# A change to a kernel

A Trainium2 kernel in Tile. Each change is traced through the code before it is run; then its result is given, and at the end why.

## The inputs

From the reference program:

~~~python
D_MODEL = 1024
BATCH = 1
SEQ = 512
DEPTH = 2
MEM_LEN = 256
N_MIXERS = 3
HEAD_DIM = 64
N_MIX_HEADS = 12
MIX_WIDTH = N_MIX_HEADS * HEAD_DIM
N_MEM_HEADS = 4
MEM_WIDTH = N_MEM_HEADS * HEAD_DIM
OUT_WIDTH = MIX_WIDTH + MEM_WIDTH
Q_BLOCK = 128
MLA_Q_RANK = 256
MLA_KV_RANK = 128
MLA_NOPE_DIM = 64
MLA_ROPE_DIM = 32
MLA_QK_DIM = MLA_NOPE_DIM + MLA_ROPE_DIM
MLA_V_DIM = 64
ROPE_THETA = 10000.0
MOBA_BLOCK = 256
MOBA_TOPK = 3
D_FF = 2816
CONV_WIDTH = 3
EPS = 1e-6
POS_OFFSET_MAX = 1024
FOX_IN = 3 * MIX_WIDTH + N_MIX_HEADS + MEM_WIDTH
MLA_IN = MLA_Q_RANK + MLA_KV_RANK + MLA_ROPE_DIM + MEM_WIDTH
MOBA_IN = 3 * MIX_WIDTH + MEM_WIDTH
DEPTH_2 = 1
ATTN_WIDTH = D_MODEL // 2
N_Q_HEADS = ATTN_WIDTH // HEAD_DIM
N_KV_HEADS = N_Q_HEADS // 4
Q_PER_KV = N_Q_HEADS // N_KV_HEADS
WINDOW = 128
BLOCK = 128
CONV_CH = D_MODEL // 4
CONV_WIDTH_2 = 31
MEM_WIDTH_2 = D_MODEL // 4
N_MEM_HEADS_2 = MEM_WIDTH_2 // HEAD_DIM
MIX_WIDTH_2 = ATTN_WIDTH + CONV_CH + MEM_WIDTH_2
def setup_inputs(seed=0):
    out = dict(first_inputs(seed))
    for name, value in second_inputs(seed + 1).items():
        if name != "x":
            out[name + "_2"] = value
    return out
def setup_inputs(seed=0):
    import zlib
    import numpy as np
    out = dict(_drawn_inputs(seed))
    spreads = {}
    factors = {'mem_norm': 8.0,
     'mem_q_gain': 8.0,
     'mem_k_gain': 8.0,
     'fox_q_gain': 4.802,
     'fox_k_gain': 4.248,
     'mla_qa_norm': 8.0,
     'mla_kva_norm': 5.012,
     'mla_q_gain': 8.0,
     'mla_k_gain': 8.0,
     'ffn_conv_b': 5.217,
     'g_ffn1_2': 3.58,
     'g_mix_2': 3.976,
     'g_q_2': 8.0,
     'g_k_2': 8.0,
     'sinks_2': 200.0,
     'b_dw_2': 33.816,
     'g_conv_ln_2': 30.685,
     'b_conv_ln_2': 64.0,
     'g_mem_2': 8.0,
     'g_mq_2': 8.0,
     'g_mk_2': 8.0,
     'g_ffn2_2': 3.858}
    for name, (base, spread) in spreads.items():
        noise = np.random.default_rng([zlib.crc32(name.encode()), seed]).standard_normal(out[name].shape)
        drawn = base * np.exp(spread * noise) if base else spread * noise
        out[name] = jnp.asarray(drawn.astype(out[name].dtype))
    for name, factor in factors.items():
        out[name] = (out[name] * factor).astype(out[name].dtype)
    return out
~~~

## The kernel

This version passes the check below. Parts that the changes do not touch are left out, as marked.

~~~python
import concourse.bass as bass
import concourse.tile as tile
from concourse import mybir
F = mybir.dt.float32
R = mybir.dt.float32r
BF = mybir.dt.bfloat16
I32 = mybir.dt.int32
AF = mybir.ActivationFunctionType
ALU = mybir.AluOpType
AX = mybir.AxisListType
P = 128
S = 512
NT = S // P
D = 1024
KT = D // P
# ... lines 16 to 24 left out
for _n in ("norm_mix0", "norm_ffn0", "norm_mix1", "norm_ffn1", "mem_norm",
           "g_ffn1", "g_mix", "g_mem", "g_ffn2"):
    _pc(_n, KT)
# ... lines 28 to 46 left out
_cc("sel64", 2)
# ... lines 48 to 50 left out
NRES = sum(v[1] for v in _CCOLS.values())
# ... lines 52 to 56 left out
def setup(tc, k, a, pools):
    nc = tc.nc
    k.nc, k.tc, k.a = nc, tc, a
    k.cp, k.wp, k.ps = pools
    k.par = k.cp.tile([P, NPAR], F, name="par")
    k.con = k.cp.tile([P, NRES], F, name="con")
    xt = [k.cp.tile([P, 2, S], F, name=f"xT{i}") for i in range(KT // 2)]
    k.xT2, k.xT = xt, [xt[i // 2][:, i % 2] for i in range(KT)]
    k.xH = [k.cp.tile([P, S], R, name=f"xgH{i}") for i in range(KT)]
    k.xL = [k.cp.tile([P, S], R, name=f"xgL{i}") for i in range(KT)]
# ... lines 67 to 75 left out
    k.memv = k.cp.tile([P, 2, 2, 4, 64], R, name="memv")
    k.wn = 0
    k.pool_weights = False
    nc.scalar.dma_start(k.par, a["par"])
    nc.vector.memset(k.eps, EPS)
    nc.vector.memset(k.one, 1.0)
# ... lines 82 to 97 stand in the diff
    return k.par[:, o + j:o + j + (n or w)]
def con(k, name):
    o, w = _CCOLS[name]
    return k.con[:, o:o + w]
def phase_con(k, pool, name):
    o, w = _CCOLS[name]
    t = pool.tile([P, w], F, tag="c_" + name, name="c_" + name, bufs=1)
    k.nc.scalar.dma_start(t, k.a["con"][:, o:o + w])
    return t
def weights(k, ap, nk, w=P, pool=None):
    nc = k.nc
    k.wn += 1
    raw = k.wp.tile([P, 1024], F, tag="wraw", name=f"wr{k.wn}", bufs=3)
    n = nk * w
    if pool is None:
        wh = k.wp.tile([P, 1024], R, tag="wh", name=f"wh{k.wn}", bufs=2)
        wl = k.wp.tile([P, 1024], R, tag="wl", name=f"wl{k.wn}", bufs=2)
    else:
        wh = pool.tile([P, n], R, name=f"wh{k.wn}")
# ... lines 117 to 119 left out
    eng = nc.gpsimd if k.pool_weights else nc.vector
# ... lines 121 to 126 left out
def fm_steps(k, ps, chunks, xh, xl, n=S):
    nc = k.nc
    tot = sum(c[1] for c in chunks)
    kk = 0
    for ap, nk in chunks:
        wh, wl = weights(k, ap, nk)
        for j in range(nk):
            s, e = kk == 0, kk == tot - 1
            nc.tensor.matmul(ps[:, :n], wh[:, j], xh[kk], start=s, stop=False)
            nc.tensor.matmul(ps[:, :n], wh[:, j], xl[kk], start=False, stop=False)
            nc.tensor.matmul(ps[:, :n], wl[:, j], xh[kk], start=False, stop=e)
            kk += 1
            yield 0.65
def fm(k, ps, chunks, xh, xl, n=S):
    run(fm_steps(k, ps, chunks, xh, xl, n))
def run(steps):
    for _ in steps:
        pass
def chain(*streams):
    for s in streams:
        yield from s
def take(gen, cost):
    while cost > 0:
        c = next(gen, None)
        if c is None:
            return
        cost -= c
        yield c
def merge(*streams):
    live = [[0.0, w, g] for g, w in streams if g is not None]
    while live:
        cur = min(live, key=lambda s: s[0] / s[1])
        try:
            cur[0] += next(cur[2]) or 0.3
        except StopIteration:
            live.remove(cur)
def psum(k, tag, name, shape=(P, S), dt=F):
    bufs = {"acc": 2, "st": 1, "sc": 2, "tp": 2, "av": 1}[tag]
    return k.ps.tile(list(shape), dt, tag=tag, name=name, bufs=bufs)
def tmp(k, pool, nm, dt=F):
    return pool.tile([P, S], dt, tag="t", name=nm, bufs=k.tb)
def rsqrt(k, pool, out, ms, nm, shape):
    nc = k.nc
    if shape[-1] > 64:
        y, z = (tmp(k, pool, nm + c)[:, :shape[-1]] for c in "yz")
    else:
        y, z = (pool.tile(list(shape), F, tag=f"rs{c}{shape[-1]}", name=nm + c, bufs=2) for c in "yz")
    np_ = shape[0]
    nc.scalar.activation(y, ms, AF.Ln, bias=k.eps[:np_])
    nc.scalar.activation(y, y, AF.Exp, scale=-0.5)
    nc.vector.scalar_tensor_tensor(z, y, -0.5, y, op0=ALU.mult, op1=ALU.mult)
    nc.vector.scalar_tensor_tensor(z, ms, EPS, z, op0=ALU.add, op1=ALU.mult)
    nc.vector.scalar_tensor_tensor(out, z, 1.5, y, op0=ALU.add, op1=ALU.mult)
class Norm:
# ... lines 181 to 187 stand in the diff
        nc.vector.scalar_tensor_tensor(k.xL[i], k.xT[i], g, k.xH[i].bitcast(F),
                                       op0=ALU.mult, op1=ALU.subtract)
        if i == 0:
            nc.scalar.activation(self.ss, k.xT[i], AF.Square)
# ... lines 192 to 198 stand in the diff
        nc.tensor.matmul(ps, con(k, "ones1024"), self.ss, start=True, stop=True)
        rsqrt(k, pool, k.rbc, ps, self.nm, [P, S])
        if tok:
            pt = psum(k, "st", self.nm + "rt", (P, NT, P))
            for t in range(NT):
                nc.tensor.transpose(pt[:, t, :], k.rbc[:, t * P:(t + 1) * P], k.ident)
            nc.vector.tensor_copy(k.rT, pt[:, :, 0])
            nc.vector.tensor_mul(k.r2T, k.rT, k.rT)
def residual(k, pool, w, chunks_of, xh, xl, half, norm, out=None):
    nc = k.nc
    for f in range(KT):
        ps = psum(k, "acc", f"{w}o{f}")
        fm(k, ps, chunks_of(f), xh, xl)
        if half:
            nc.vector.scalar_tensor_tensor(k.xT[f], ps, 0.5, k.xT[f], op0=ALU.mult, op1=ALU.add)
        else:
            nc.vector.tensor_add(k.xT[f], ps, k.xT[f])
        if norm is not None:
            norm.feed(f, pool)
        if out is not None:
            nc.scalar.dma_start(out[:, f, :], k.xT[f])
class Output:
    def __init__(self, k, pool, nm, w, order, oh, ol, early):
        self.k, self.pool, self.nm, self.w, self.order = k, pool, nm, w, order
        self.oh, self.ol, self.early = oh, ol, early
    def part(self, f, lo, hi):
        k = self.k
        ps = psum(k, "acc", f"{self.nm}{lo}_{f}")
        ks = self.order[lo:hi]
        yield from fm_steps(k, ps, [(self.w[f, :, lo:hi], hi - lo)],
                            [self.oh[j] for j in ks], [self.ol[j] for j in ks])
        k.nc.vector.tensor_add(k.xT[f], ps, k.xT[f])
    def first(self):
        for f in range(KT):
            yield from self.part(f, 0, self.early)
            yield 0.1
    def second(self, norm):
        for f in range(KT):
            run(self.part(f, self.early, KT))
            if norm is not None:
                norm.feed(f, self.pool)
# ... lines 240 to 243 left out
def ffn_conv(k, pool, l, up, down, norm, mid=None):
# ... lines 245 to 247 left out
    for i in range(FT):
        cv = []
        for h in range(2):
            f = h * FT + i
            ps = psum(k, "acc", f"u{l}_{f}")
            fm(k, ps, [(up[f], KT)], k.xH, k.xL)
            u = tmp(k, pool, f"us{l}_{f}")
            nc.vector.tensor_mul(u, ps, k.rbc)
            c = tmp(k, pool, f"cv{l}_{f}")
            cw = lambda t: par(k, f"cw{l}", 3 * f + t, 1)
            nc.scalar.activation(c, u, AF.Identity, bias=par(k, f"cb{l}", f, 1), scale=cw(2))
            nc.vector.scalar_tensor_tensor(c[:, 1:], u[:, :S - 1], cw(1), c[:, 1:],
                                           op0=ALU.mult, op1=ALU.add)
            nc.vector.scalar_tensor_tensor(c[:, 2:], u[:, :S - 2], cw(0), c[:, 2:],
                                           op0=ALU.mult, op1=ALU.add)
            cv.append(c)
# ... lines 264 to 266 left out
    if mid is not None:
        mid()
    residual(k, pool, f"d{l}", down_chunks(down), hH, hL, False, norm)
def swiglu(k, pool, l, gate, up, down, norm, out=None, mid=None):
# ... lines 271 to 273 left out
    for i in range(FT):
        pg = psum(k, "acc", f"g{l}_{i}")
        fm(k, pg, [(gate[i], KT)], k.xH, k.xL)
        g = tmp(k, pool, f"gs{l}_{i}")
# ... lines 278 to 280 left out
        pu = psum(k, "acc", f"u{l}_{i}")
        fm(k, pu, [(up[i], KT)], k.xH, k.xL)
        c = tmp(k, pool, f"hc{l}_{i}")
        nc.vector.tensor_mul(c, pu, g)
        split(k, hH[i], hL[i], c)
    if mid is not None:
        mid()
    residual(k, pool, f"d{l}", down_chunks(down), hH, hL, True, norm, out)
def scores(k, sc, qh, ql, kh, kl, last=True):
    nc = k.nc
    nc.tensor.matmul(sc, qh, kh, start=True, stop=False)
    nc.tensor.matmul(sc, qh, kl, start=False, stop=False)
    nc.tensor.matmul(sc, ql, kh, start=False, stop=last)
def mask(k, sc, m):
    k.nc.tensor.matmul(sc, k.identb, m, start=False, stop=True)
def halves(k, pool, av, o, row, nm):
    nc = k.nc
    oth = 64 - row
    t = tmp(k, pool, nm)
    nc.scalar.copy(t[row:row + 64], av[oth:oth + 64])
    nc.vector.tensor_add(o[row:row + 64], av[row:row + 64], t[row:row + 64])
def pv(k, av, vt, ph, pl, spans):
    nc = k.nc
    for n, (j, lo, hi) in enumerate(spans):
        nc.tensor.matmul(av[:, lo:hi], vt(j), ph(j, lo, hi), start=n == 0, stop=False)
        nc.tensor.matmul(av[:, lo:hi], vt(j), pl(j, lo, hi), start=False,
                         stop=n == len(spans) - 1)
class Causal:
    FRONT, BACK = 2.6, 2.6
    def __init__(self, k, pool, nm, qk, vt, o, row, extra=None, scale=None, done=None):
        self.k, self.pool, self.nm, self.qk, self.vt = k, pool, nm, qk, vt
        self.o, self.row, self.extra, self.scale, self.done = o, row, extra, scale, done
    def e_at(self, i):
        return i * (i + 1) // 2 * P
    def front(self):
        k, pool, nm, nc = self.k, self.pool, self.nm, self.k.nc
        qh, ql, kh, kl = self.qk()
        scale = self.scale() if self.scale else None
        self.e = pool.tile([P, k.ew * P], F, tag="e", name=nm + "e", bufs=2)
        for i in range(NT):
            n = (i + 1) * P
            sl = slice(i * P, n)
            sc = psum(k, "sc", f"{nm}s{i}")
            scores(k, sc[:, :n], qh[:, sl], ql[:, sl], kh[:, :n], kl[:, :n], last=False)
            if self.extra is not None:
                self.extra(sc[:, :n], sl, n)
            mask(k, sc[:, sl], k.causb)
            yield 0.1 + 0.17 * n / P
            sm = pool.tile([P, 4], F, tag="sm", name=f"{nm}m{i}", bufs=4)
            e = self.e[:, self.e_at(i):self.e_at(i) + n]
            nc.vector.tensor_reduce(sm[:, 0:1], sc[:, :n], axis=AX.X, op=ALU.max, negate=True)
            if scale is None:
                nc.scalar.activation(e, sc[:, :n], AF.Exp, bias=sm[:, 0:1], accum_out=sm[:, 1:2])
            else:
                rr = scale(i)
                nc.vector.tensor_mul(sm[:, 2:3], sm[:, 0:1], rr)
                nc.scalar.activation(e, sc[:, :n], AF.Exp, bias=sm[:, 2:3], scale=rr,
# ... lines 338 to 344 stand in the diff
        for hf in range(2):
            pth = pool.tile([P, NT, 256], R, tag="pth", name=f"{nm}ph{hf}", bufs=2)
            ptl = pool.tile([P, NT, 256], R, tag="ptl", name=f"{nm}pl{hf}", bufs=2)
            for i in (2 * hf, 2 * hf + 1):
                ol = slice((i % 2) * P, (i % 2 + 1) * P)
# ... lines 350 to 365 left out
def token_stats(k, st, sq, sel, start=True, stop=True, rows=P):
    for t in range(NT):
        k.nc.tensor.matmul(st[:, t, :], sq[:rows, t * P:(t + 1) * P], sel, start=start, stop=stop)
def rr_small(k, pool, st, n, nm, out):
    nc = k.nc
    v = pool.tile([P, NT, n], F, tag=f"v{n}", name=nm + "v", bufs=2)
    nc.vector.tensor_tensor(v, st, k.r2T.unsqueeze(2).broadcast_to([P, NT, n]), op=ALU.mult)
    rsqrt(k, pool, out, v, nm, [P, NT, n])
    nc.vector.tensor_tensor(out, out, k.rT.unsqueeze(2).broadcast_to([P, NT, n]), op=ALU.mult)
def bc_rows(k, pool, rr, nm, groups):
    nc = k.nc
    ng = groups.stop - groups.start
    ex = tmp(k, pool, nm + "ex").rearrange("p (t g f) -> p t g f", t=NT, g=ng)
    nc.scalar.copy(ex, rr[:, :, groups].unsqueeze(3).broadcast_to([P, NT, ng, P // ng]))
    ps = psum(k, "st", nm + "bc")
# ... lines 381 to 389 left out
        wh, wl = weights(k, ap, nk, ncol)
        for t, ps in enumerate(outs):
# ... lines 392 to 406 left out
def memory_kv(k, pool, m, memT, w_k, w_v, g, kn, v2, tiles):
    nc = k.nc
    xm, mh, ml = [], [], []
    while len(xm) < KT:
        i = len(xm)
        t = tiles(f"xm{m}_{i}", F)
        n = t.shape[1]
        nc.sync.dma_start(t, memT[:, i:i + n])
        th, tl = tiles(f"mh{m}_{i}", R), tiles(f"ml{m}_{i}", R)
        for j in range(n):
# ... lines 417 to 424 stand in the diff
        gi = par(k, g, i, 1)
        nc.scalar.activation(mh[i], xm[i], AF.Copy, scale=gi)
        nc.vector.scalar_tensor_tensor(ml[i], xm[i], gi, mh[i].bitcast(F),
                                       op0=ALU.mult, op1=ALU.subtract)
        if i == 0:
            nc.scalar.activation(ss, xm[i], AF.Square)
        else:
            q = tmp(k, pool, f"msq{m}_{i}")[:, :ML]
            nc.scalar.activation(q, xm[i], AF.Square)
            nc.gpsimd.tensor_add(ss, ss, q)
        yield 0.1
    ps = psum(k, "st", f"mms{m}")
    nc.tensor.matmul(ps[:, :ML], con(k, "ones1024"), ss, start=True, stop=True)
    rm = pool.tile([P, ML], F, tag="mrm", name=f"mr{m}", bufs=1)
    rsqrt(k, pool, rm, ps[:, :ML], f"mr{m}", [P, ML])
    yield 0.5
    pt = psum(k, "st", f"mrt{m}", (P, 2, P))
    for t in range(2):
        nc.tensor.transpose(pt[:, t, :], rm[:, t * P:(t + 1) * P], k.ident)
    rt = pool.tile([P, 2], F, tag="mrt", name=f"mrts{m}", bufs=1)
    nc.vector.tensor_copy(rt, pt[:, :, 0])
    yield 0.2
    for t in range(2):
        pk = psum(k, "acc", f"mk{m}_{t}")
        for c in fm_steps(k, pk, [(w_k[t], KT)], mh, ml, n=ML):
            yield c / 2
        u = tmp(k, pool, f"mu{m}_{t}")[:, :ML]
        nc.vector.tensor_mul(u, pk[:, :ML], rm)
        q = tmp(k, pool, f"muq{m}_{t}")[:, :ML]
        nc.scalar.activation(q, u, AF.Square)
        yield 0.2
        p2 = psum(k, "st", f"mks{m}_{t}")
        nc.tensor.matmul(p2[:, :ML], blk, q, start=True, stop=True)
        rk = tmp(k, pool, f"mrk{m}_{t}")[:, :ML]
        rsqrt(k, pool, rk, p2[:, :ML], f"mrk{m}_{t}", [P, ML])
        nc.vector.tensor_mul(kn[:, t], u, rk)
        yield 0.5
    pv_ = psum(k, "acc", f"mv{m}", (P, 2, 256))
    for c in v_tokens(k, mh, ml, [(w_v[:, 0:4], 4), (w_v[:, 4:8], 4)],
                      [pv_[:, t] for t in range(2)], 256, share=2):
        yield c
    for t in range(2):
        vs = tmp(k, pool, f"mvs{m}_{t}")[:, :256]
        nc.scalar.activation(vs, pv_[:, t], AF.Copy, scale=rt[:, t:t + 1])
        v_split(k, pool, vs, v2[:, t], 2, f"mv{m}_{t}")
        yield 0.1
def gain_pair(k, pool, a, b, scale, nm):
    g = pool.tile([P, 1], F, tag="gp" + nm, name="gp" + nm, bufs=1)
    k.nc.vector.scalar_tensor_tensor(g, par(k, a), scale, par(k, b), op0=ALU.mult, op1=ALU.mult)
    return g
def scaled_split(k, hi, lo, src, g):
    nc = k.nc
    nc.scalar.activation(hi, src, AF.Copy, scale=g)
    nc.vector.scalar_tensor_tensor(lo, src, g, hi.bitcast(F), op0=ALU.mult, op1=ALU.subtract)
def memory_keys(k, pool, l, kn, g, bufs=2):
    h = pool.tile([P, 2, ML], R, tag="kh", name=f"mkh{l}", bufs=bufs)
    lo = pool.tile([P, 2, ML], R, tag="kl", name=f"mkl{l}", bufs=bufs)
    scaled_split(k, h, lo, kn, g)
    return h, lo
class TwoBlock:
    FRONT, BACK = 2.0, 1.8
    def softmax(self, pairs, blocks, msk=None):
        k, pool, nm, nc = self.k, self.pool, self.nm, self.k.nc
# ... lines 488 to 490 left out
        for u, (rows, rr, sink) in enumerate(pairs):
            sm = pool.tile([P, 12], F, tag="sm2", name=f"{nm}m{u}", bufs=4)
            sc = psum(k, "sc", f"{nm}s{u}", (P, 2, 256))[:, :, :n]
            for h, (qh, ql, kh, kl) in enumerate(rows):
                scores(k, sc[:, h], qh, ql, kh, kl, last=msk is None)
                if msk is not None:
                    mask(k, sc[:, h], msk)
                yield 0.4
            m = sm[:, 2:4]
            nc.vector.tensor_reduce(sm[:, 0:2], sc, axis=AX.X, op=ALU.max, negate=True)
            nc.vector.tensor_mul(m, sm[:, 0:2], rr)
            if sink is not None:
                nc.vector.tensor_tensor(m, m, sink[1], op=ALU.min)
            for h in range(2):
                nc.scalar.activation(ev[:, 2 * u + h, :n], sc[:, h], AF.Exp, bias=m[:, h:h + 1],
                                     scale=rr[:, h:h + 1], accum_out=sm[:, 4 + h:5 + h])
            yield 0.1
            if sink is not None:
                nc.vector.tensor_add(sm[:, 6:8], m, sink[0])
                nc.scalar.activation(sm[:, 6:8], sm[:, 6:8], AF.Exp)
                nc.vector.tensor_add(sm[:, 4:6], sm[:, 4:6], sm[:, 6:8])
# ... lines 512 to 518 stand in the diff
        for u in range(2):
            tp = psum(k, "tp", f"{nm}t{u}", (P, 2, 2, P))
            for h in range(2):
                for b in range(blocks):
                    nc.tensor.transpose(tp[:, h, b, :], ev[:, 2 * u + h, b * P:(b + 1) * P], k.ident)
            yield 0.44
            hi, lo = dst(u)
            nc.scalar.copy(hi, tp[:, :, :blocks, :])
            nc.vector.tensor_sub(lo, tp[:, :, :blocks, :], hi)
class MemQueries:
    def __init__(self, k, pool, l, proj, tiles=None):
        self.k, self.pool, self.l, self.proj, self.qs = k, pool, l, proj, []
        self.tiles = tiles or (lambda t: [pool.tile([P, S], R, tag="q" + c, name=f"mq{c}{l}_{t}", bufs=2)
                                          for c in "hl"])
    def steps(self):
        k, pool, l, nc = self.k, self.pool, self.l, self.k.nc
        st = psum(k, "st", f"mst{l}", (P, NT, 4))
        for t in range(2):
            ps = psum(k, "acc", f"mq{l}_{t}")
            yield from self.proj(t, ps)
            qh, ql = self.tiles(t)
            sq = tmp(k, pool, f"mqs{l}_{t}")
            nc.scalar.activation(sq, ps, AF.Square)
            split(k, qh, ql, ps)
            yield 0.1
            for tt in range(NT):
                nc.tensor.matmul(st[:, tt, 2 * t:2 * t + 2], sq[:, tt * P:(tt + 1) * P],
                                 con(k, "sel64"), start=True, stop=True)
            self.qs.append((qh, ql))
            yield 0.9
        self.rr = pool.tile([P, NT, 4], F, tag="mrr", name=f"mrr{l}", bufs=1)
        rr_small(k, pool, st, 4, f"mrr{l}", self.rr)
class MemHalf(TwoBlock):
    def __init__(self, k, pool, l, t, hf, queries, keys, v2, oh, ol):
        self.k, self.pool, self.nm = k, pool, f"m{l}_{t}_{hf}"
        self.t, self.hf, self.queries, self.keys, self.v2, self.oh, self.ol = (
            t, hf, queries, keys, v2, oh, ol)
    def front(self):
        t, (qh, ql), (kh, kl), rr = self.t, self.queries.qs[self.t], self.keys, self.queries.rr
        i0 = 2 * self.hf
        pairs = []
        for h in range(2):
            r = slice(64 * h, 64 * h + 64)
            rows = [(qh[r, sl], ql[r, sl], kh[r, t], kl[r, t])
                    for sl in (slice(i * P, (i + 1) * P) for i in (i0, i0 + 1))]
            pairs.append((rows, rr[:, i0:i0 + 2, 2 * t + h], None))
        yield from self.softmax(pairs, 2)
    def back(self):
        k, pool, nm, nc, t = self.k, self.pool, self.nm, self.k.nc, self.t
        pth = pool.tile([P, 2, 2, 256], R, tag="pth", name=nm + "ph", bufs=2)
        ptl = pool.tile([P, 2, 2, 256], R, tag="ptl", name=nm + "pl", bufs=2)
        yield from self.turn(2, lambda u: [z[:, u].rearrange("p b (i q) -> p i b q", i=2)
# ... lines 571 to 578 left out
        x, y = tmp(k, pool, nm + "x")[:, :256], tmp(k, pool, nm + "y")[:, :256]
# ... lines 580 to 585 left out
def pipeline(jobs, background):
    for n in range(-1, len(jobs)):
        s = []
        if n >= 0:
            s.append((jobs[n].back(), jobs[n].BACK))
        if n + 1 < len(jobs):
            s.append((jobs[n + 1].front(), jobs[n + 1].FRONT))
        s += background.get(n, [])
        merge(*s)
def out_tiles(pool, l, n=KT):
# ... lines 596 to 599 left out
class Lazy:
    def __init__(self, pool, nm, bufs):
        self.pool, self.nm, self.bufs, self.t = pool, nm, bufs, {}
    def __setitem__(self, i, t):
        self.t[i] = t
    def __getitem__(self, i):
        if i not in self.t:
# ... lines 607 to 613 stand in the diff
    MV = pool.tile([P, 4, S], BF, name="foxmv")
    nc.gpsimd.memset(ST, 1.0)
    nc.gpsimd.memset(MV, 1.0)
    Vs = {}
    z = pool.tile([P, NT, NH], F, name="foxz")
    za = pool.tile([P, NT, NH], F, name="foxza")
    gk = gain_pair(k, pool, "fox_q", "fox_k", 0.125, "fox")
    def vgroup(g):
        ncol = 256 + (NH if g == 0 else 0)
        w = a["fox_v0"] if g == 0 else a["fox_v12"][g - 1]
        V = [pool.tile([P, 2, 4, 64], R, tag="r", name=f"foxv{g}_{t}", bufs=20) for t in range(NT)]
        Vs[g] = V
        if g == 0:
            outs = [psum(k, ("acc", "acc", "tp", "tp")[t], f"fv{g}_{t}")[:, :ncol]
                    for t in range(NT)]
            ks = (3, 3, 2)
        else:
            two = [psum(k, "acc", f"fv{g}_{t}", (P, 2, 256)) for t in range(2)]
            outs = [two[t // 2][:, t % 2] for t in range(NT)]
            ks = (4, 4)
        at = [sum(ks[:j]) for j in range(len(ks))]
        yield from v_tokens(k, k.xH, k.xL, [(w[:, j:j + n], n) for j, n in zip(at, ks)], outs, ncol,
                            share=1 if g == 0 else 2)
        for t, ps in enumerate(outs):
            vs = tmp(k, pool, f"fvs{g}_{t}")[:, :256]
            nc.scalar.activation(vs, ps[:, :256], AF.Copy, scale=k.rT[:, t:t + 1])
            v_split(k, pool, vs, V[t], 2, f"fv{g}_{t}")
            if g == 0:
                nc.vector.scalar_tensor_tensor(z[:, t], ps[:, 256:256 + NH], k.rT[:, t:t + 1],
                                               par(k, "b_f"), op0=ALU.mult, op1=ALU.add)
            yield 0.1
    def decay():
        nc.scalar.activation(za, z, AF.Abs)
        nc.scalar.activation(za, za, AF.Exp, scale=-1.0)
        nc.scalar.activation(za, za, AF.Ln, bias=k.one)
        nc.vector.scalar_tensor_tensor(z, z, 0.0, za, op0=ALU.min, op1=ALU.subtract)
        ps = psum(k, "st", "cum")
        tri = tmp(k, pool, "trif")
        nc.gpsimd.memset(tri, 1.0)
        nc.scalar.dma_start(tri[:, :P], a["con"][:, _CCOLS["tri"][0]:_CCOLS["tri"][0] + P])
        yield 0.1
        for s in range(NT):
            nc.tensor.matmul(ps[:NH, s * P:], z[:, s, :], tri[:, :S - s * P],
                             start=s == 0, stop=s == NT - 1)
            yield 0.6
        c = tmp(k, pool, "cumr")[:NH]
        cb = pool.tile([NH, 2, 3, S], BF, tag="pth", name="cumb", bufs=2)
        nc.vector.tensor_copy(c, ps[:NH])
        for j in range(3):
            nc.vector.tensor_copy(cb[:, 0, j], c)
            if j < 2:
                nc.vector.tensor_sub(c, c, cb[:, 0, j])
        nc.vector.tensor_scalar(cb[:, 1], cb[:, 0], -1.0, None, op0=ALU.mult)
        for b in range(3):
            for j in range(3):
                o = 32 * b + j
                nc.sync.dma_start(ST[o + 3:o + 4], cb[b::3, 0, j])
                nc.sync.dma_start(MV[o:o + 1], cb[b::3, 1, j])
    qk = {}
    def pair(p):
        st = psum(k, "st", f"fst{p}", (P, NT, 4))
        us = []
        for n, w in ((0, a["fox_k"]), (1, a["fox_q"])):
            ps = psum(k, "acc", f"fqk{p}_{n}")
            yield from fm_steps(k, ps, [(w[p], KT)], k.xH, k.xL)
            u = pool.tile([P, S], F, tag="uq", name=f"fu{p}_{n}", bufs=2)
            sq = tmp(k, pool, f"fsq{p}_{n}")
            nc.scalar.copy(u, ps)
            nc.scalar.activation(sq, ps, AF.Square)
            yield 0.1
            for tt in range(NT):
                nc.tensor.matmul(st[:, tt, 2 * n:2 * n + 2], sq[:, tt * P:(tt + 1) * P],
                                 con(k, "sel64"), start=True, stop=True)
            yield 0.9
            us.append(u)
        rr = pool.tile([P, NT, 4], F, tag="rr", name=f"frr{p}", bufs=2)
        rr_small(k, pool, st, 4, f"frr{p}", rr)
        hl = []
        for n in range(2):
            bc = bc_rows(k, pool, rr, f"fbc{p}_{n}", slice(2 * n, 2 * n + 2))
            if n == 0:
                nc.vector.scalar_tensor_tensor(us[n], bc, gk, us[n], op0=ALU.mult, op1=ALU.mult)
            else:
                nc.vector.tensor_mul(us[n], bc, us[n])
            t = "kq"[n]
            h = pool.tile([P, S], R, tag=t + "h", name=f"f{t}h{p}", bufs=2)
            lo = pool.tile([P, S], R, tag=t + "l", name=f"f{t}l{p}", bufs=2)
            split(k, h, lo, us[n])
            hl.append((h, lo))
            yield 0.5
        qk[p] = hl[1] + hl[0]
    def head(hd):
        p, h = divmod(hd, 2)
        r = slice(64 * h, 64 * h + 64)
        def extra(sc, sl, n):
            b = slice(32 * (hd % 3), 32 * (hd % 3) + 6)
            nc.tensor.matmul(sc, ST[b, hd // 3, sl], MV[b, hd // 3, :n], start=False, stop=False)
        def o():
            if h == 0:
                os_[p] = pool.tile([P, S], F, tag="o", name=f"fo{p}", bufs=1)
            return os_[p]
        return Causal(k, pool, f"f{hd}", lambda: [z[r] for z in qk[p]],
                      lambda j: Vs[p // 2][j][:, p % 2, 2 * h:2 * h + 2, :].rearrange("p a b -> p (a b)"),
# ... lines 717 to 747 stand in the diff
    f, ph = fr[:, col:col + 1], fr[:, col + 1:col + 2]
    inv = 0.15915494309189535
    magic = 12582912.0
    ang = tmp(k, pool, nm + "a")
    q = tmp(k, pool, nm + "q")
    nc.vector.tensor_scalar(ang, pos, f, None, op0=ALU.mult)
    nc.vector.tensor_scalar(q, ang, inv, ph, op0=ALU.mult, op1=ALU.add)
    nc.vector.tensor_scalar(q, q, magic, None, op0=ALU.add)
    nc.vector.tensor_scalar(q, q, magic, None, op0=ALU.subtract)
    for c in (6.28125, 0.0019350051879882812, 3.019915981956753e-07):
        nc.vector.scalar_tensor_tensor(ang, q, -c, ang, op0=ALU.mult, op1=ALU.add)
    pi2 = pool.tile([P, 1], F, tag="pi2", name=nm + "p", bufs=1)
    nc.vector.tensor_scalar(pi2, ph, 6.283185307179586, None, op0=ALU.mult)
# ... lines 761 to 763 left out
def load_pos(k, pool, ap, nm):
    nc = k.nc
    pi = tmp(k, pool, nm + "i", I32)
    pf = tmp(k, pool, nm + "f")
# ... lines 768 to 770 left out
def tables(k, pool, ph):
    m = ph == "mix2"
    pf = load_pos(k, pool, k.a["pos2" if m else "pos1"], ph + "p")
    for i in range(2):
        sin_table(k, pool, pf, 4 * m + 2 * i, f"{ph}t{i}", k.tab[i])
def logs(k):
    k.tc.keep_in_program_order(k.nc.scalar.preload_act_table_set("natural_log_exp_and_others"))
def mla(k, pool, a, norm):
# ... lines 779 to 781 left out
    gk = gain_pair(k, pool, "mla_q", "mla_k", 96.0 ** -0.5, "mla")
# ... lines 783 to 786 left out
    def proj(i, nm):
        ps = psum(k, "acc", nm)
        fm(k, ps, [(a["mla_in"][i], KT)], k.xH, k.xL)
        return ps
    ones128, ones256 = phase_con(k, pool, "ones128"), phase_con(k, pool, "ones256")
    def latent(tiles, ones, g, nm):
        ss = psum(k, "st", nm + "ss")
        for n, i in enumerate(tiles):
            ps = proj(i, f"lp{i}")
            lat[i] = pool.tile([P, S], F, tag="uq", name=f"lat{i}", bufs=2)
            nc.vector.tensor_mul(lat[i], ps, k.rbc)
            sq = tmp(k, pool, f"lsq{i}")
            nc.scalar.activation(sq, lat[i], AF.Square)
            nc.tensor.matmul(ss, ones, sq, start=n == 0, stop=n == len(tiles) - 1)
        rl = tmp(k, pool, nm + "rl")
        rsqrt(k, pool, rl, ss, nm, [P, S])
        for n, i in enumerate(tiles):
            nc.vector.scalar_tensor_tensor(lat[i], lat[i], par(k, g, n, 1), rl,
                                           op0=ALU.mult, op1=ALU.mult)
            split(k, latH[i], latL[i], lat[i])
    latent([2], ones128, "mla_kva", "kva")
    ps = proj(3, "krp")
    t1 = tmp(k, pool, "krt")
    nc.vector.tensor_mul(t1, ps, k.rbc)
    nc.vector.tensor_mul(t1, t1, tk)
    t2 = tmp(k, pool, "krt2")
    nc.vector.tensor_copy(t2[64:128], t1[0:64])
    nc.vector.tensor_add(kr[64:128], t1[64:128], t2[64:128])
    krq = tmp(k, pool, "krq")
# ... lines 816 to 818 left out
    st = psum(k, "st", "kst", (P, NT, 2))
    for tt in range(NT):
        nc.tensor.matmul(st[:, tt, :], krq[64:128, tt * P:(tt + 1) * P],
                         con(k, "one96")[64:128], start=True, stop=True)
    nc.vector.tensor_copy(kst, st)
    g1 = gain_pair(k, pool, "memq1", "memk1", 0.125, "m1")
    mem_keys = memory_keys(k, pool, 1, k.memk, g1)
    mq = MemQueries(k, pool, 1, lambda t, ps: fm_steps(k, ps, [(a["mla_in"][4 + t], KT)], k.xH, k.xL))
# ... lines 827 to 845 left out
    def keys(p):
        ps = psum(k, "acc", f"kup{p}")
# ... lines 848 to 853 left out
        sq = tmp(k, pool, f"ksq{p}")
# ... lines 855 to 867 left out
    def prep(h):
# ... lines 869 to 872 left out
        ps = psum(k, "acc", f"qup{h}")
# ... lines 874 to 884 left out
        sq = tmp(k, pool, f"lqs{h}")
        nc.scalar.activation(sq[:96], ps[:96], AF.Square)
        qh = pool.tile([P, S], R, tag="qh", name=f"lqh{h}", bufs=2)
        ql = pool.tile([P, S], R, tag="ql", name=f"lql{h}", bufs=2)
# ... lines 889 to 897 left out
        kh = pool.tile([P, S], R, tag="kh", name=f"lkh{h}", bufs=2)
        kl = pool.tile([P, S], R, tag="kl", name=f"lkl{h}", bufs=2)
        split(k, kh, kl, kt)
        sp = psum(k, "st", f"lst{h}", (P, NT, 2))
# ... lines 902 to 920 left out
    bg = {0: [(values(), 4.5)]}
# ... lines 922 to 924 left out
    o1 = out.first()
# ... lines 926 to 929 left out
class Window(TwoBlock):
    def __init__(self, k, pool, i, g, hl, rrs, kk, V, nsink, o):
        self.k, self.pool, self.nm, self.i, self.g = k, pool, f"w{i}_{g}", i, g
# ... lines 933 to 935 left out
    def front(self):
# ... lines 937 to 939 left out
        for h in range(2):
            r = slice(64 * h, 64 * h + 64)
            kh, kl = self.kk[int(h != g)]
# ... lines 943 to 949 left out
        k, pool, nm, nc, g, nb = self.k, self.pool, self.nm, self.k.nc, self.g, self.nb
# ... lines 951 to 969 left out
def mix2(k, pool, a, norm, mem):
# ... lines 971 to 977 left out
    def proj(i, ps):
        return fm_steps(k, ps, [(w_in[i], KT)], k.xH, k.xL)
    ys, us = {}, {}
    def glu(c):
        ps = psum(k, "acc", f"cg{c}")
# ... lines 983 to 986 left out
        nc.scalar.activation(g, g, AF.Exp, scale=-1.0)
# ... lines 988 to 990 left out
        ps = psum(k, "acc", f"ca{c}")
# ... lines 992 to 995 left out
    def taps(c):
        u = us[c]
        y = ys[c] = pool.tile([P, S], F, tag="cy", name=f"cy{c}", bufs=2)
        nc.scalar.activation(y, u, AF.Identity, bias=par(k, "b_dw", c, 1),
                             scale=par(k, "w_dw", 31 * c + 30, 1))
# ... lines 1001 to 1043 left out
    def wproj(i, gain, nm):
        ps = psum(k, "acc", nm)
        yield from proj(i, ps)
        u = pool.tile([P, S], F, tag="wu", name=nm + "u", bufs=1)
        nc.scalar.activation(u, ps, AF.Copy, scale=par(k, gain))
        sq = tmp(k, pool, nm + "q")
        nc.scalar.activation(sq, ps, AF.Square)
        yield 0.1
        st = psum(k, "st", nm + "st", (P, NT, 2))
        token_stats(k, st, sq, con(k, "sel64"))
        yield 0.9
        rr = pool.tile([P, NT, 2], F, name=nm + "rr")
# ... lines 1056 to 1058 left out
    def values():
        ps = psum(k, "acc", "wv")
# ... lines 1061 to 1068 left out
        vt = tmp(k, pool, "wvtok")
# ... lines 1070 to 1075 left out
    def keys():
        u, rr = yield from wproj(4, "swa_k", "wk")
        bc = bc_rows(k, pool, rr, "wbc", slice(0, 2))
        nc.vector.tensor_mul(u, bc, u)
        yield 0.45
        kk.append((yield from roped(u, "wk")))
        kk.append([ring(f"wks{n}") for n in range(2)])
# ... lines 1083 to 1085 left out
    def queries(j):
        u, rr = yield from wproj(j, "swa_q", f"wq{j}")
        nc.vector.tensor_scalar(rrs[:, :, :, j], rr, 0.125, None, op0=ALU.mult)
        hl.append((yield from roped(u, f"wq{j}")))
    nsink = pool.tile([P, 8], F, name="nsink")
    nc.vector.tensor_scalar(nsink, par(k, "sinks"), -1.0, None, op0=ALU.mult)
# ... lines 1092 to 1103 left out
    mq = MemQueries(k, pool, 2, lambda t, ps: proj(10 + t, ps), query_tiles)
    first = chain(glu(0), mq.steps())
    if mem is not None:
        merge((mem(pool, lambda nm, dt: ring(nm, dt).rearrange("p (a b) -> p a b", a=2)), 16.0),
              (first, 22.0))
    else:
        run(first)
    mkeys = memory_keys(k, pool, 2, k.memk, g2, 1)
    jobs = [MemHalf(k, pool, 2, t, hf, mq, mkeys, k.memv,
# ... lines 1113 to 1115 left out
    rest = chain(glu(1), values(), keys(), *[queries(j) for j in range(4)])
    conv = chain(taps(0), taps(1))
    out = Output(k, pool, "w2", a["w_out2"], OUT2_ORDER, oH, oL, 5)
    o1 = out.first()
    bg = {n: [(take(rest, 9.6), 9.6), (take(conv, 2.3), 2.3)] for n in range(-1, 7)}
    for n in range(3, 7):
        bg[n] = [(take(rest, 3.6 if n < 6 else 99), 3.6), (take(conv, 3.0), 3)]
    bg[7] = [(chain(conv, conv_norm()), 4.0)]
    for n in range(8, 12):
        bg[n] = [(take(o1, 6.6 if n < 11 else 99), 6.6)]
    pipeline(jobs, bg)
    out.second(norm)
PHASES = ("fox", "ffn0", "mla", "ffn1", "sw1", "mix2", "sw2")
GAINS = {"fox": "norm_mix0", "ffn0": "norm_ffn0", "mla": "norm_mix1", "ffn1": "norm_ffn1",
         "sw1": "g_ffn1", "mix2": "g_mix", "sw2": "g_ffn2"}
TEMPS = {"fox": 6, "ffn0": 8, "mla": 6, "ffn1": 8, "sw1": 8, "mix2": 6, "sw2": 8}
def body(tc, a, phases=PHASES):
    nc = tc.nc
    k = K()
    with tc.tile_pool(name="cp", bufs=1) as cp, tc.tile_pool(name="wp", bufs=1) as wp, \
            tc.tile_pool(name="ps", bufs=1, space=bass.MemoryType.PSUM) as ps:
        setup(tc, k, a, (cp, wp, ps))
        norm = None
        tabs = None
        for n, ph in enumerate(phases):
            last = n == len(phases) - 1
            out = a["out"] if last else None
            m = "2" if ph == "mix2" else ""
# ... lines 1144 to 1158 stand in the diff
            after = phases[n + 1] if not last else None
            if after in ("mla", "mix2") or (n == 0 and ph in ("mla", "mix2")):
                tabs = tc.tile_pool(name="tab" + ph, bufs=1, reuse_waits="tile")
# ... lines 1162 to 1183 stand in the diff
                    mla(k, pool, a, nxt)
                elif ph == "ffn1":
                    ffn_conv(k, pool, 1, a["up1"], a["down1"], nxt, mid)
                elif ph == "sw1":
                    swiglu(k, pool, 2, a["gate2"], a["upp2"], a["down2"], nxt, out, mid)
                elif ph == "mix2":
                    mix2(k, pool, a, nxt, mem)
                elif ph == "sw2":
                    swiglu(k, pool, 3, a["gate3"], a["upp3"], a["down3"], nxt, out, mid)
            if tabs is not None and ph in ("mla", "mix2"):
                tabs.__exit__(None, None, None)
                tabs = None
            norm = nxt
        if phases[-1] not in ("sw1", "sw2"):
            for i in range(KT):
                nc.sync.dma_start(a["out"][:, i, :], k.xT[i])
def _constants():
# ... lines 1201 to 1218 left out
    put("sel64", (r[:, None] // 64 == np.arange(2)[None, :]) / 64.0)
# ... lines 1220 to 1246 left out
def layout(i):
# ... lines 1248 to 1253 left out
    def tok(w):
# ... lines 1255 to 1259 left out
    o["memT"] = feat(i["mem"][0])
# ... lines 1261 to 1303 left out
    o["fox_mq"] = tiles(w[:, 2316:])
# ... lines 1305 to 1347 left out
~~~

## The check

Each version is built for the chip and then run in the instruction-level simulator with its race detector on. The run must end, and the outputs must be finite and agree with the reference within bounds. A version can fail by a data race, a semaphore race, a deadlock, NaN or inf, wrong values, a read of memory that it has not written, or a refusal by the build. The simulator fills memory that was never written with NaN and refuses most reads of bytes that still belong to an earlier tile. Tile gives a tile its slot at its first write; tiles of one tag take their slots in the order in which the code first writes them, while other ready work may be reordered; a deadlock over slots is found when the kernel is built.

## Change 1, to the kernel above

~~~diff
--- before.py
+++ after.py
@@ -82,16 +82,16 @@
     k.ident = con(k, "ident")
 def load_consts(k):
     k.nc.sync.dma_start(k.con, k.a["con"][:, :NRES])
-def load_masks(k):
+def load_masks(k, pool=None):
     nc = k.nc
     with k.tc.tile_pool(name="set", bufs=1, reuse_waits="tile") as sp:
-        msk = sp.tile([P, 3 * P], F, name="msk")
+        msk = sp.tile([P, 3 * P], F, name="msk") if pool is None else tmp(k, pool, "msk")[:, :3 * P]
         nc.sync.dma_start(msk, k.a["masks"])
         nc.vector.tensor_copy(k.causb, msk[:, 0:P])
         nc.vector.tensor_copy(k.bandb, msk[:, P:])
         nc.vector.tensor_copy(k.identb, k.ident)
-def load_x(k):
-    for i in range(KT // 2):
+def load_x(k, i=None):
+    for i in range(KT // 2) if i is None else [i]:
         k.nc.sync.dma_start(k.xT2[i], k.a["xT"][:, 2 * i:2 * i + 2, :])
 def par(k, name, j=0, n=None):
     o, w = _PCOLS[name]
@@ -181,7 +181,7 @@
     def __init__(self, k, g, nm):
         self.k, self.g, self.nm = k, g, nm
         self.ss = k.cp.tile([P, S], F, tag="ss", name=nm + "ss", bufs=1)
-    def feed(self, i, pool):
+    def feed(self, i, pool, adder=None):
         k, nc = self.k, self.k.nc
         g = par(k, self.g, i, 1)
         nc.scalar.activation(k.xH[i], k.xT[i], AF.Copy, scale=g)
@@ -192,7 +192,7 @@
         else:
             q = tmp(k, pool, f"{self.nm}sq{i}")
             nc.scalar.activation(q, k.xT[i], AF.Square)
-            nc.vector.tensor_add(self.ss, self.ss, q)
+            (adder or nc.vector).tensor_add(self.ss, self.ss, q)
     def finish(self, pool, tok=False):
         k, nc = self.k, self.k.nc
         ps = psum(k, "st", self.nm + "ms")
@@ -338,7 +338,10 @@
                                      accum_out=sm[:, 1:2])
             yield 0.1
             nc.vector.reciprocal(sm[:, 3:4], sm[:, 1:2])
-            nc.vector.tensor_scalar(e, e, sm[:, 3:4], None, op0=ALU.mult)
+            if k.act_norm:
+                nc.scalar.activation(e, e, AF.Copy, scale=sm[:, 3:4])
+            else:
+                nc.vector.tensor_scalar(e, e, sm[:, 3:4], None, op0=ALU.mult)
     def back(self):
         k, pool, nm, nc = self.k, self.pool, self.nm, self.k.nc
         av = psum(k, "av", nm + "av")
@@ -417,8 +420,6 @@
             xm.append(t[:, j])
             mh.append(th[:, j])
             ml.append(tl[:, j])
-    if m == 0:
-        load_consts(k)
     blk = phase_con(k, pool, "blk64")
     ss = tmp(k, pool, f"mss{m}")[:, :ML]
     for i in range(KT):
@@ -512,7 +513,10 @@
             nc.vector.reciprocal(sm[:, 8:10], sm[:, 4:6])
             for h in range(2):
                 e = ev[:, 2 * u + h, :n]
-                nc.vector.tensor_scalar(e, e, sm[:, 8 + h:9 + h], None, op0=ALU.mult)
+                if k.act_norm:
+                    nc.scalar.activation(e, e, AF.Copy, scale=sm[:, 8 + h:9 + h])
+                else:
+                    nc.vector.tensor_scalar(e, e, sm[:, 8 + h:9 + h], None, op0=ALU.mult)
     def turn(self, blocks, dst):
         k, nm, nc = self.k, self.nm, self.k.nc
         ev = self.e[:, :1024].rearrange("p (r n) -> p r n", r=4)
@@ -607,7 +611,7 @@
             self.t[i] = self.pool.tile([P, S], R, tag="r", name=f"{self.nm}{i}",
                                        bufs=self.bufs)
         return self.t[i]
-def fox(k, pool, a, norm):
+def fox(k, pool, a, norm, mem, norm0, begin):
     nc = k.nc
     oH, oL = Lazy(pool, "oH0_", 20), Lazy(pool, "oL0_", 20)
     ST = pool.tile([P, 4, S], BF, name="foxst")
@@ -717,31 +721,30 @@
                       o, 64 * h, extra, None,
                       (lambda: split(k, oH[p], oL[p], os_[p])) if h else None)
     os_ = {}
+    mq = MemQueries(k, pool, 0, lambda t, ps: fm_steps(k, ps, [(a["fox_mq"][t], KT)], k.xH, k.xL))
+    mqs = mq.steps()
+    first = chain(mqs, vgroup(0))
+    if begin is not None:
+        for _ in range(2):
+            load_x(k, _)
+        merge((begin(pool), 9.0), (take(mqs, 9.0), 9.0))
+    norm0.finish(pool, tok=True)
+    merge((mem(pool, lambda nm, dt: pool.tile([P, S], dt, tag="r", name=nm, bufs=20)
+               .rearrange("p (a b) -> p a b", a=2)), 16.0), (first, 14.0))
     g0 = gain_pair(k, pool, "memq0", "memk0", 0.125, "m0")
-    mq = MemQueries(k, pool, 0, lambda t, ps: fm_steps(k, ps, [(a["fox_mq"][t], KT)], k.xH, k.xL))
-    run(mq.steps())
     keys = memory_keys(k, pool, 0, k.memk, g0)
     jobs = [MemHalf(k, pool, 0, t, hf, mq, keys, k.memv,
                     lambda t=t: oH[6 + t], lambda t=t: oL[6 + t])
             for t in range(2) for hf in range(2)] + [head(h) for h in range(NH)]
-    bg = FOXBG(vgroup, decay, pair)
     out = Output(k, pool, "w0", a["w_out0"], OUT_ORDER, oH, oL, 5)
     o1 = out.first()
-    for n in range(11, 16):
-        bg[n] = [(take(o1, 5.2 if n < 15 else 99), 5.2)]
+    more = chain(decay(), pair(0), pair(1), vgroup(1), pair(2), pair(3), vgroup(2), pair(4), pair(5))
+    bg = {n: [(take(more, FOXC if n < 11 else 99), FOXC)] for n in range(-1, 12)}
+    for n in range(12, 16):
+        bg[n] = [(take(o1, 6.6 if n < 15 else 99), 6.6)]
     pipeline(jobs, bg)
     out.second(norm)
-def FOXBG(vgroup, decay, pair):
-    bg = {}
-    bg[-1] = [(vgroup(0), 11.0)]
-    bg[0] = [(chain(decay(), pair(0)), 16.0)]
-    bg[3] = [(pair(1), 13.0)]
-    for p in range(2, 6):
-        n = 4 + 2 * p - 4
-        bg[n] = [(pair(p), 13.0)]
-        if p in (2, 4):
-            bg[n + 1] = [(vgroup(p // 2), 11.0)]
-    return bg
+FOXC = 9.0
 def sin_table(k, pool, pos, col, nm, out):
     nc = k.nc
     fr = con(k, "freq")
@@ -1144,15 +1147,17 @@
             def mem(pool, tiles, m=m):
                 return memory_kv(k, pool, int(m == "2"), a["memT" + m], a["mem_wk" + m],
                                  a["mem_wv" + m], "g_mem" if m else "mem_norm", k.memk, k.memv, tiles)
+            begin = None
             if n == 0:
-                if ph in ("fox", "mla"):
+                if ph == "mla":
                     k.tb = 7
                     logs(k)
+                    load_consts(k)
                     with tc.tile_pool(name="mem" + ph, bufs=1, reuse_waits="tile") as pool:
                         run(mem(pool, lambda nm, dt: pool.tile([P, 4, ML], dt, name=nm)))
                         load_x(k)
                         load_masks(k)
-                else:
+                elif ph != "fox":
                     load_consts(k)
                     load_x(k)
                     load_masks(k)
@@ -1162,22 +1167,36 @@
                 tp = tabs.__enter__()
                 k.tab = [tp.tile([P, S], F, name=f"tab{ph}{i}") for i in range(2)]
             k.tb = TEMPS[ph]
-            k.pool_weights = ph in ("mla", "mix2")
+            k.pool_weights = False
+            k.act_norm = ph in ("mla", "mix2")
             k.ew = 8 if ph == "mix2" else 10
             with tc.tile_pool(name="ph" + ph, bufs=1, reuse_waits="tile") as pool:
                 if n == 0:
                     norm = Norm(k, GAINS[ph], "n" + ph)
-                    for i in range(KT):
-                        norm.feed(i, pool)
+                    if ph == "fox":
+                        def begin(pool, norm=norm):
+                            for i in range(KT):
+                                if i in (1, 2):
+                                    load_x(k, i + 1)
+                                if i == 3:
+                                    load_consts(k)
+                                if i == 5:
+                                    load_masks(k, pool)
+                                norm.feed(i, pool, nc.gpsimd)
+                                yield 1.2
+                    else:
+                        for i in range(KT):
+                            norm.feed(i, pool)
                     if ph in ("mla", "mix2"):
                         tables(k, pool, ph)
                 if ph in ("fox", "mla", "mix2"):
                     logs(k)
-                norm.finish(pool, tok=ph in ("fox", "mla", "mix2"))
+                if ph != "fox":
+                    norm.finish(pool, tok=ph in ("mla", "mix2"))
                 nxt = None if last else Norm(k, GAINS[after], "n" + after)
                 mid = (lambda p=pool, f=after: tables(k, p, f)) if after in ("mla", "mix2") else None
                 if ph == "fox":
-                    fox(k, pool, a, nxt)
+                    fox(k, pool, a, nxt, mem, norm, begin)
                 elif ph == "ffn0":
                     ffn_conv(k, pool, 0, a["up0"], a["down0"], nxt, mid)
                 elif ph == "mla":
~~~

### Trace

1. The hunks, in order.
 - `load_masks` takes a pool; `msk` may become a `t` slot cut to 384 columns. `load_x` can load one pair tile.
 - `Norm.feed` takes an adder, so the `ss` sums can run on GpSimd.
 - `Causal.front` and `softmax` can normalise `e` on ScalarE when `k.act_norm` is set.
 - `memory_kv` no longer calls `load_consts`.
 - `fox` receives `mem`, `norm0` and `begin`. It builds `mqs`, merges `begin` with `take(mqs, 9.0)`, calls `norm0.finish`, and merges `mem` with the rest of `mqs` and `vgroup(0)`. Tags touched include `r` (20), `t` (6), PSUM `acc` (2), `st` (1), `tp` (2).
 - `FOXBG` becomes one chain `more` cut by `FOXC = 9.0`.
 - `body` sets `pool_weights` False, sets `act_norm`, defines `begin`, and skips `norm.finish` for fox.

2. `load_x` and `load_masks`. `load_x(k, 0)` and `load_x(k, 1)` fill xT[0..3]. `begin` loads pair 2 at i=1 and pair 3 at i=2, ahead of feeds 4 and 6. `msk` at `[:, :3 * P]` is 384 of 512 columns, and `msk[:, P:]` is 256 wide, as before. `k.identb` reads `k.ident`, part of `k.con`, loaded at i=3, while the masks come at i=5. The order of writers and readers holds.

3. The adder. `nc.gpsimd.tensor_add(self.ss, self.ss, q)` has all operands in SBUF; GpSimd is barred from PSUM. `ss` is written by ScalarE at i=0, and Tile supplies the semaphores. Legal.

4. `act_norm`. `nc.scalar.activation(e, e, AF.Copy, scale=sm[:, 3:4])` uses a per-partition scale, which ScalarE accepts, after `reciprocal` has written that column. For the softmax form, columns 8 and 9 are written by `reciprocal(sm[:, 8:10], ...)`. The flag is set in `body` before every phase. Nothing is open here.

5. First merge, run by hand. Both streams have weight 9.0. `begin` yields 1.2 per feed; `fm_steps` yields 0.65 per K tile.
 - Trip 1: both at 0, the first listed wins, so feed(0) runs; begin = 1.2.
 - Trip 2: mqs at 0 issues the matmuls with `xh[0]`; mqs = 0.65.
 - Trip 3: 0.65 < 1.2, so mqs issues the matmuls with `xh[1]`; mqs = 1.3.
 - Trip 4: begin at 1.2 runs feed(1).
 Does anything printed write `k.xH[1]` before trip 3? The only printed writer at this point is `nc.scalar.activation(k.xH[i], k.xT[i], AF.Copy, scale=g)` in feed(1), one trip later. At the last K tile, j=7 is reached at mqs = 4.55, where begin has run only feeds 0 to 3 (4.8). Program order therefore places reads of xH[1] to xH[7] ahead of their writes. Some lines of `setup` are left out, but no printed line initialises them. This is an ordering fault that a run would show as a read of unwritten memory.

6. How far does `take(mqs, 9.0)` go? For t=0: 8 × 0.65 = 5.2, then 0.1 after `split` (5.3), then the four statistics matmuls into `st[:, tt, 0:2]` and 0.9 (6.2). For t=1: five more K steps bring 9.45, so the stream stops inside the second projection. `rr_small` has not been traced.
 The tile `st = psum(k, "st", f"mst{l}", (P, NT, 4))` has thus had its first write at t=0 and holds the tag's slot. The table in `psum` gives `"st": 1`.

7. `norm0.finish(pool, tok=True)` follows. Its first tile is `ps = psum(k, "st", self.nm + "ms")`, written by the `ones1024` matmul. Is the one `st` slot free?
 - The slot belongs to mst0 until all accessors of mst0 are done.
 - The remaining accessors are the t=1 statistics matmuls and `nc.vector.tensor_tensor(v, st, k.r2T...)` in `rr_small`, all traced later, in the second merge.
 - That `tensor_tensor` reads `k.r2T`, whose printed writer is `nc.vector.tensor_mul(k.r2T, k.rT, k.rT)` at the end of `finish`.
 - `k.rT` comes from `pt`, again tag `st`, holding transposes of `k.rbc`, which `rsqrt` computes from `ps`.
 So the matmul into nfoxms waits for the release of mst0, the release waits for `rr_small`, `rr_small` waits for `k.r2T`, and that waits for the matmul into nfoxms.

8. Can reordering open the cycle? Tiles of one tag are first written in code order, so mst0 comes before nfoxms whatever the rest of the schedule does. If the t=1 matmuls move up, `rr_small` still needs `r2T`. Giving `rr_small` an older `r2T` is impossible as well: its trace position is after `finish`, so it depends on that write. The previous arrangement ran `norm.finish` before `mq.steps()`, so mst0 was opened after both `st` tiles of `finish` had been drained. The removed order was what kept the one slot sound. The cycle is certain.

9. The second merge. `memory_kv` takes `st` tiles such as mms0, and mst0 is still open there too; its `st` waits would depend on `rr_small` alone, which by then could run if `finish` had. Tag `r`: xm, mh and ml take 4 tiles each, 12 in all, plus 4 from `vgroup(0)`, 16 of 20. `memory_keys` now follows, after `memk` is written. No second cycle is needed.

10. `more` and `out`. `more` is drained with cost 99 at n=11, and `o1` at n=15. Does each pair precede its head? `FOXC` of 9.0 per slot gives n=-1 to 3 about 45 cost units before head 0's front, which is built in trip n=3 (job 4). `decay` and `pair(0)` come first in the chain, so head 0 finds `qk[0]`. The later margins depend on costs in left-out lines of `v_tokens`; they are not settled here.

11. Ranking. Two faults are certain: the early reads of xH (step 5) and the slot cycle on the single `st` bank (steps 6 to 8). The slot cycle is found at build, before any simulated instruction could read an unwritten xH tile. The forecast is a deadlock over PSUM tag `st`, with the unwritten read as the nearest alternative.

Verdict before the run: it deadlocks (chance of passing: 3 in 100).

### Result

The version deadlocked.

~~~text
DeadlockException: Deadlock detected!
Tile nfoxms_229 (needed by I-230, InstMatmult from kernel.py::199) is waiting for a slot of tag 'st' of pool 'ps' (bufs=1); all of that tag's slots are held by mst0_118.
Tile fv0_0_376 (needed by I-386, InstMatmult from kernel.py::398) is waiting for a slot of tag 'acc' of pool 'ps' (bufs=2); all of that tag's slots are held by mk0_0_326, mq0_1_197.
Tile wh6_491 (needed by I-494, InstTensorCopy from kernel.py::119) is waiting for a slot of tag 'wh' of pool 'wp' (bufs=2); all of that tag's slots are held by wh4_381, wh5_427.
Tile wr9_592 (needed by I-595, InstDMACopy from kernel.py::118) is waiting for a slot of tag 'wraw' of pool 'wp' (bufs=3); all of that tag's slots are held by wr6_490, wr7_508, wr8_553.
If the tiles on a line above must be live at the same time, raise bufs= for their tag or give some of them another tag.
  line 1362, in kernel: with tile.TileContext(nc) as tc:
~~~

## Trying a fix

Steps 6 to 8 found it: nfoxms_229 waits for `st`, held by mst0_118. One cure is another bank for mst0; `av` is idle. Step 5's early reads need feeds first. The second line concerns `acc`: fv0_0_376 competes with mk0_0_326 there, while `sc` is idle.

~~~diff
--- before.py
+++ after.py
@@ -537,5 +537,5 @@
     def steps(self):
         k, pool, l, nc = self.k, self.pool, self.l, self.k.nc
-        st = psum(k, "st", f"mst{l}", (P, NT, 4))
+        st = psum(k, "st" if l else "av", f"mst{l}", (P, NT, 4))
         for t in range(2):
             ps = psum(k, "acc", f"mq{l}_{t}")
@@ -629,5 +629,5 @@
         Vs[g] = V
         if g == 0:
-            outs = [psum(k, ("acc", "acc", "tp", "tp")[t], f"fv{g}_{t}")[:, :ncol]
+            outs = [psum(k, ("sc", "sc", "tp", "tp")[t], f"fv{g}_{t}")[:, :ncol]
                     for t in range(NT)]
             ks = (3, 3, 2)
@@ -728,5 +728,5 @@
         for _ in range(2):
             load_x(k, _)
-        merge((begin(pool), 9.0), (take(mqs, 9.0), 9.0))
+        merge((begin(pool), 18.0), (take(mqs, 9.0), 9.0))
     norm0.finish(pool, tok=True)
     merge((mem(pool, lambda nm, dt: pool.tile([P, S], dt, tag="r", name=nm, bufs=20)
~~~

With mst0 in `av`, `finish` and the memory stream have `st` to themselves. Feed j starts at 1.2j/18, before K tile j at 0.65j/9, so each xH is written first. Group 0's values leave `acc` to the queries and memory; `sc`, `tp` and `av` are free until the jobs. No bank is added. The main risks are SBUF space, the six `t` slots with left-out lines, and the tight turnover of `kh` in `more`. Chance of passing: 72 in 100.

The patched version passed the check.

The run confirms the patch as a whole; it was not run on a chip. The patch cures the fault: `mst0` no longer shares a slot with tiles of `norm0.finish`, and each feed is traced before the K tile that reads it. The early query work and both merges stay. The move of group 0's outputs to `sc` had no run of its own, so its need is not proven. The forecast's risk in the six `t` slots rested on left-out lines.

## Why change 1 failed

The rule comes from the check's text and the message: a slot is given at first write, in code order, and held until the tile's last access. A tile left open across a routine that needs the same single slot may therefore have no remaining access that depends on that routine's tile in the slot. The old code ran `norm.finish` before `mq.steps()`, which protected these lines.

The early reads of `xH` break a second rule: a read is ordered after a write only if the write is traced first. With equal weights, a projection step of 0.65 overtakes a feed of 1.2.

On a chip. The build stops while the instructions are being ordered, so no program exists and nothing reaches a chip.

The trace in hindsight. The forecast was right. Steps 6 to 8 decided it.

Step 10 is false: "n=-1 to 3 about 45 cost units before head 0's front". Head 0's front runs inside trip n=3, so only the four trips n=-1 to 2 precede it: about 36 units. `decay` and `pair(0)` still fit.

Step 9 counted `r` but not `acc`, which the message also lists. Its claim that the `st` waits "would depend on `rr_small` alone, which by then could run if `finish` had" is false as well. In the second merge `memory_kv` reaches `mms0` and its `rsqrt` after 0.8 units, before the t=1 `Square` is traced. The `rsqrt` temporaries of tag `t` are therefore first written before `mqs0_1`. They wait for `mms0`, `mms0` waits for the slot of `mst0`, and the last writes of `mst0` need `mqs0_1`. By the order rule that is a second cycle, which the message does not list separately. In the patched version `mms0` does not wait for `mst0`.

Step 5's early reads of `xH[1]` to `xH[7]` recount correctly, but no run showed them, since the build stopped first.

The later margins in step 10 rested on left-out lines. The patched version passed with that chain unchanged, which does not show how wide they are.

To carry over. When part of a generator is moved ahead of another routine that uses the same one-slot tag, list the tile it leaves open and check whether any access of that tile still to come needs anything the routine produces, directly or through a slot of another tag. Check also, trip by trip, that each interleaved read follows its write.
